# A change to a kernel

A Trainium2 kernel in Tile for eight cores. Each change is traced through the code before it is run; then its result is given, and at the end why.

## The inputs

From the reference program:

~~~python
D_MODEL = 2048
BATCH = 1
SEQ = 256
DEPTH = 1
CHUNK = 64
N_MEM = 256
MIX_WIDTH = D_MODEL
CONV_CH = MIX_WIDTH // 2
CONV_WIDTH = 31
SGU_CH = MIX_WIDTH - CONV_CH
SGU_GROUPS = 8
SGU_GROUP_DIM = SGU_CH // SGU_GROUPS
GMLP_CHUNK = 128
XA_HEADS = 4
XA_HEAD_DIM = D_MODEL // XA_HEADS
D_FF = 5632
MACARON_SCALE = 0.5
RMS_EPS = 1e-6
LN_EPS = 1e-5
kernel_name = "hybrid_conformer_conv_gmlp_macaron"
_drawn_inputs = setup_float32
def setup_float32(seed: int = 0) -> dict:
    key = jax.random.key(0)
    ks = jax.random.split(key, 32)
    L, D, F = DEPTH, D_MODEL, D_FF
    def nrm(k, shape, fan_in):
        return jax.random.normal(k, shape, jnp.float32) * (fan_in ** -0.5)
    def gain(k, shape):
        return 1.0 + 0.05 * jax.random.normal(k, shape, jnp.float32)
    def bias(k, shape, s=0.02):
        return s * jax.random.normal(k, shape, jnp.float32)
    return {
        "x": jax.random.normal(ks[0], (BATCH, SEQ, D), jnp.float32),
        "mem": jax.random.normal(ks[1], (BATCH, N_MEM, D), jnp.float32),
        "ffn1_norm": gain(ks[2], (L, D)),
        "ffn1_w_in": nrm(ks[3], (L, D, 2 * F), D),
        "ffn1_w_out": nrm(ks[4], (L, F, D), F),
        "mix_norm": gain(ks[5], (L, D)),
        "w_mix_in": nrm(ks[6], (L, D, 2 * CONV_CH + 2 * SGU_CH), D),
        "conv_w": nrm(ks[7], (L, CONV_WIDTH, CONV_CH), CONV_WIDTH),
        "conv_b": bias(ks[8], (L, CONV_CH)),
        "conv_ln_g": gain(ks[9], (L, CONV_CH)),
        "conv_ln_b": bias(ks[10], (L, CONV_CH)),
        "sgu_ln_g": gain(ks[11], (L, SGU_CH)),
        "sgu_ln_b": bias(ks[12], (L, SGU_CH)),
        "sgu_w": nrm(ks[13], (L, SGU_GROUPS, GMLP_CHUNK, GMLP_CHUNK), GMLP_CHUNK),
        "sgu_b": 1.0 + 0.1 * jax.random.normal(ks[14], (L, SGU_GROUPS, GMLP_CHUNK), jnp.float32),
        "out_norm_conv": gain(ks[15], (L, CONV_CH)),
        "out_norm_sgu": gain(ks[16], (L, SGU_CH)),
        "w_mix_out": nrm(ks[17], (L, MIX_WIDTH, D), MIX_WIDTH),
        "xattn_norm": gain(ks[18], (L, D)),
        "mem_norm": gain(ks[19], (L, D)),
        "w_q": nrm(ks[20], (L, D, D), D),
        "w_kv": nrm(ks[21], (L, D, 2 * D), D),
        "w_o": nrm(ks[22], (L, D, D), D),
        "ffn2_norm": gain(ks[23], (L, D)),
        "ffn2_w_in": nrm(ks[24], (L, D, 2 * F), D),
        "ffn2_w_out": nrm(ks[25], (L, F, D), F),
        "final_norm": gain(ks[26], (D,)),
    }
def setup_float32(seed=0):
    import zlib
    import numpy as np
    out = dict(_drawn_inputs(seed))
    spreads = {}
    factors = {'conv_b': 2.772,
     'conv_ln_b': 5.714,
     'sgu_ln_g': 3.541,
     'sgu_ln_b': 8.0,
     'xattn_norm': 8.0,
     'mem_norm': 8.0,
     'ffn2_norm': 3.941}
    for name, (base, spread) in spreads.items():
        noise = np.random.default_rng([zlib.crc32(name.encode()), seed]).standard_normal(out[name].shape)
        drawn = base * np.exp(spread * noise) if base else spread * noise
        out[name] = __import__('jax').numpy.asarray(drawn.astype(out[name].dtype))
    for name, factor in factors.items():
        out[name] = (out[name] * factor).astype(out[name].dtype)
    return out
def setup_inputs():
    return {k: jnp.asarray(v).astype(jnp.bfloat16) for k, v in setup_float32(0).items()}
~~~

## The kernel

This version passes the check below. Parts that the changes do not touch are left out, as marked.

~~~python
from contextlib import ExitStack, contextmanager
import concourse.bass as bass
import concourse.tile as tile
from concourse import mybir
from concourse.masks import make_identity
BF = mybir.dt.bfloat16
H = mybir.dt.float16
F32 = mybir.dt.float32
I32 = mybir.dt.int32
ALU = mybir.AluOpType
ACTF = mybir.ActivationFunctionType
AX = mybir.AxisListType
GROUPS = [list(range(8))]
ALL8 = ("core_a", "core_b", "hbm")
D = 2048
KT = 16
FPC = 704
RMS_EPS = 1e-6
LN_EPS = 1e-5
CUTS = [(0, 160), (160, 96)]
def input_shard_spec():
    v = (None, ALL8)
    return {
        "ffn1_w_out": (None, ALL8, None),
        "ffn2_w_out": (None, ALL8, None),
        "mix_norm": v,
        "xattn_norm": v,
        "ffn2_norm": v,
        "final_norm": (ALL8,),
        "conv_w": (None, None, ALL8),
        "conv_b": v,
        "conv_ln_g": v,
        "conv_ln_b": v,
        "sgu_ln_g": v,
        "sgu_ln_b": v,
        "sgu_w": (None, ALL8, None, None),
        "sgu_b": (None, ALL8, None),
        "out_norm_conv": v,
        "out_norm_sgu": v,
        "w_mix_out": (None, None, ALL8),
        "w_q": (None, None, ("core_a", "core_b")),
        "w_o": (None, None, ALL8),
    }
BEHIND = {
    "rs1_0": 6,
    "e2_0": 9.5,
    "e3_0": 5,
    "rs1_1": 4.5,
    "e4_0": 0,
    "e2_1": 1.5,
    "ek": 3,
    "e5_0": 0,
    "e3_1": 3,
    "e4_1": 3,
    "ev0": 0,
    "ev1": 3,
    "e6_0": 0,
    "e5_1": 6,
    "e7_0": 3.5,
    "e6_1": 4.5,
    "e7_1": 40,
}
class Plan:
    def __init__(self, dma):
        self.dma, self.on, self.gate, self.pe_end, self.end = dma, False, 0.0, 0.0, 0.0
        self.free = {"PE": 0.0, "ACT": 0.0, "DVE": 1.0, "Pool": 0.0}
        self.avail, self.arr = {}, {}
    def op(self, eng, name, args, kw):
        if not self.on:
            return
        aps = [a for a in list(args) + list(kw.values()) if hasattr(a, "shape") and hasattr(a, "name")]
        if not aps:
            return
        out = kw.get("out", aps[0])
        ins = [a for a in aps if a is not out]
        outs = [out] + [kw[k] for k in ("accum_out",) if k in kw]
        n = 1
        for d in out.shape[1:]:
            n *= d
        if eng == "PE":
            n = ins[-1].shape[-1] if name == "transpose" else n
            d = n * (0.0021 if ins[-1].dtype == F32 else 0.00052)
        elif eng == "ACT":
            d = 0.1 + n * 0.00083 + (0.09 if len(outs) > 1 else 0.0)
        elif eng == "DVE":
            if name in ("tensor_reduce", "reduce_max"):
                n = 1
                for e in ins[0].shape[1:]:
                    n *= e
            d = 0.07 + n * (0.0006 if out.dtype == H and n > 300 else 0.001)
        else:
            d = 0.55
        t = self.free[eng]
        for a in ins:
            t = max(t, self.avail.get(a.name, 0.0) + 0.13)
        t += d
        self.free[eng] = t
        for o in outs:
            self.avail[o.name] = t if eng != "PE" else t + 0.07
        if eng == "PE":
            self.pe_end = t
        self.end = max(self.end, t)
    def load(self, nm, dur):
        self.dma = max(self.dma, self.gate) + dur
        self.arr[nm] = self.dma + 1.8
    def send(self, nm, dur, src, dst):
        t = max(self.free["Pool"], self.avail.get(src.name, 0.0) + 0.1)
        self.free["Pool"] = t + 0.1
        self.gate = t + 1.0
        self.dma = max(self.dma, t + 0.5) + dur
        self.arr[nm] = self.avail[dst.name] = self.dma + 0.9
    def run(self, threads):
        live = []
        for prio, g in threads:
            wait, pe, tmin = next(g)
            live.append([tmin, prio, pe, g, None])
        now = 0.0
        while live:
            for x in live:
                if x[4] and all(n in self.arr for n in x[4]):
                    x[0], x[4] = max([x[0], now] + [self.arr[n] for n in x[4]]), None
            cand = [
                (max(x[0], self.free["PE"] if x[2] > 0.25 else 0.0), x[1], i) for i, x in enumerate(live) if not x[4]
            ]
            best = None
            for key, prio, i in sorted(cand):
                pe = live[i][2]
                if any(p < prio and live[j][2] > 0 and k < key + pe - 0.5 for k, p, j in cand if j != i):
                    continue
                best = i
                break
            if not cand:
                raise RuntimeError("the plan waits for " + repr([x[4] for x in live]))
            if best is None:
                best = min(cand)[2]
            x = live[best]
            self.end = self.pe_end = max(x[0], 0.0)
            try:
                wait, pe, tmin, *prio = next(x[3])
                now = max(now, x[0])
                x[0], x[2] = self.end if wait > 0.25 else self.pe_end, pe
                if isinstance(tmin, tuple):
                    x[4] = tmin
                else:
                    x[0] = max(x[0], tmin)
                if prio:
                    x[1] = prio[0]
            except StopIteration:
                live.pop(best)
class Eng:
    def __init__(self, eng, name, plan):
        self.eng, self.name, self.plan = eng, name, plan
    def __getattr__(self, attr):
        f = getattr(self.eng, attr)
        def call(*args, **kw):
            self.plan.op(self.name, attr, args, kw)
            return f(*args, **kw)
        return call
def kernel(tc, ins, outs):
    nc = tc.nc
    V, A, G, T, S = nc.vector, nc.scalar, nc.gpsimd, nc.tensor, nc.sync
    ET = mybir.EngineType
    pid_s = S.partition_id()
    pid_v = V.partition_id()
    M = Plan(11.7)
    V, A, G, T = Eng(V, "DVE", M), Eng(A, "ACT", M), Eng(G, "Pool", M), Eng(T, "PE", M)
    with ExitStack() as es:
        es.enter_context(nc.allow_non_contiguous_dma(reason="small vectors"))
        const = es.enter_context(tc.tile_pool(name="const", bufs=1))
        wpool = es.enter_context(tc.tile_pool(name="wpool", bufs=1))
        act = es.enter_context(tc.tile_pool(name="act", bufs=1))
        work = es.enter_context(tc.tile_pool(name="work", bufs=2))
        psA = es.enter_context(tc.tile_pool(name="psA", bufs=5, space=bass.MemoryType.PSUM))
        psB = es.enter_context(tc.tile_pool(name="psB", bufs=3, space=bass.MemoryType.PSUM))
        loads = []
        depth = [3]
        queue = []
        gate = [None]
        def after(i, on, why):
            tc.add_manual_dep(
                i.ins, on.ins.name, mybir.DependencyInfo(mybir.DependencyClass.Sync, mybir.DependencyReason.DATA), reason=why
            )
        def load(out, in_, nm=None):
            i = S.dma_start(out=out, in_=in_)
            if M.on:
                n = 1
                for d in in_.shape:
                    n *= d
                M.load(nm, n * 2 / 330e3 * (2 if in_.shape[-1] < 256 else 1))
            if gate[0] is not None:
                after(i, gate[0], "behind a send")
            elif len(loads) >= depth[0]:
                after(i, loads[-depth[0]], "pace loads")
            loads.append(i)
            return i
        vec1 = const.tile([16, 128], BF, name="vec1")
        S.dma_start(out=vec1[:], in_=ins["ffn1_norm"][0, :].rearrange("(k p) -> k p", p=128))
        xn_t = act.tile([128, 2, D], BF, name="xn", tag="natA")
        xn = [xn_t[:, 0, :], xn_t[:, 1, :]]
        load(xn[0], ins["x"][0, 0:128, :])
        idf = const.tile([128, 128], F32, name="idf")
        make_identity(nc, idf[:])
        idb = const.tile([128, 128], BF, name="idb")
        V.tensor_copy(out=idb[:], in_=idf[:])
        idh = const.tile([128, 128], H, name="idh")
        V.tensor_copy(out=idh[:], in_=idf[:])
        idq = const.tile([128, 128], H, name="idq")
        V.tensor_scalar(idq[:], idf[:], 0.25, None, ALU.mult)
        onesf = const.tile([128, 128], F32, name="onesf")
        V.memset(onesf[:], 1.0)
        onesb = const.tile([128, 128], BF, name="onesb")
        V.memset(onesb[:], 1.0)
        mhalf = const.tile([128, 2], F32, name="mhalf")
        V.memset(mhalf[:], -0.5)
        zero = const.tile([128, 1], F32, name="zero")
        V.memset(zero[:], 0.0)
        oD = const.tile([128, 2], BF, name="oD")
        V.memset(oD[:, 0:1], 1.0 / D)
        V.memset(oD[:, 1:2], 1.0 / 1024)
        vecs = const.tile([64, 128], BF, name="vecs")
        V.memset(vecs[:], 0.0)
        apad = const.tile([128, 30 + 256], H, name="apad")
        V.memset(apad[:, 0:30], 0.0)
        sel = const.tile([128, 64], F32, name="sel")
        V.tensor_scalar(sel[:], idf[:, bass.ds((pid_v % 2) * 64, 64)], 512.0, None, ALU.mult)
        gap = const.tile([1, 1], F32, name="gap")
        dummy = const.tile([128, 1], F32, name="dummy")
        SEG = [(0, 0, 256), (1, 0, 320), (0, 256, 448), (1, 320, 384)]
        OFF = [0, 256, 576, 1024]
        F0 = (0, 128, 320, 448, 576, 256)
        last_out = const.tile([128, D], BF, name="last_out")
        G.memset(last_out[64:128, :], 0.0)
        def ffn_loads(pre, w_in, w_out):
            wv = w_in[0].rearrange("(k p) f -> p k f", p=128)
            win, wout, todo = {}, {}, []
            def one_in(gu, c0, cn, off, kc):
                if kc not in win:
                    win[kc] = wpool.tile([128, 8, 1408], BF, name=f"{pre}win{kc}", tag=f"win{kc}")
                load(
                    win[kc][:, :, off : off + cn],
                    wv[:, kc * 8 : kc * 8 + 8, bass.ds(pid_s * FPC + (gu * 5632 + c0), cn)],
                    f"{pre}in{off}",
                )
            def one_out(k):
                kp = 128 if k < 5 else 64
                t = last_out if k == 5 else wpool.tile([128, D], BF, name=f"{pre}wout{k}", tag=f"wout{k}")
                load(t[:kp, :], w_out[0, F0[k] : F0[k] + kp, :], f"{pre}out{k}")
                wout[k] = t
            for (gu, c0, cn), off in zip(SEG, OFF):
                for kc in range(2):
                    todo.append(lambda gu=gu, c0=c0, cn=cn, off=off, kc=kc: one_in(gu, c0, cn, off, kc))
            for k in range(6):
                todo.append(lambda k=k: one_out(k))
            return win, wout, todo
        win1, wout1, todo = ffn_loads("f1", ins["ffn1_w_in"], ins["ffn1_w_out"])
        todo[0]()
        todo[1]()
        load(xn[1], ins["x"][0, 128:256, :])
        for f in todo[2:]:
            f()
        xs_own = []
        for h in range(2):
            t = const.tile([128, 256], BF, name=f"xso{h}")
            S.dma_start(out=t[:], in_=ins["x"][0, h * 128 : (h + 1) * 128, bass.ds(pid_s * 256, 256)])
            xs_own.append(t)
        wmi = wpool.tile([128, KT, 4, 128], BF, name="wmi")
        wmiv = ins["w_mix_in"][0].rearrange("(k p) f -> p k f", p=128)
        def q_mi(b, c):
            load(wmi[:, c * 8 : c * 8 + 8, b, :], wmiv[:, c * 8 : c * 8 + 8, bass.ds(pid_s * 128 + b * 1024, 128)], f"wmi{b}")
        wkvv = ins["w_kv"][0].rearrange("(k p) f -> p k f", p=128)
        def get(nm, shape, tag, dt=BF):
            if nm not in w:
                w[nm] = wpool.tile(shape, dt, name=nm, tag=tag)
            return w[nm]
        def q_16(nm, tag, v, c):
            load(get(nm, [128, KT, 256], tag)[:, c * 8 : c * 8 + 8, :], v[:, c * 8 : c * 8 + 8, :], nm)
        wmov = ins["w_mix_out"][0].rearrange("(k p) f -> p k f", p=128)
        def q_q(c):
            wqv = ins["w_q"][0].rearrange("(k p) f -> p k f", p=128)
            load(get(f"wq{c}", [128, 4, 512], f"wout{c}")[:], wqv[:, c * 4 : c * 4 + 4, :], "wq")
        wov = ins["w_o"][0].rearrange("(k p) f -> p k f", p=128)
        w = {}
        def two(fn, *a, need=None):
            for c in range(2):
                queue.append((need, lambda c=c: fn(*a, c)))
        def q_mem(h):
            load(memn[:, h, :], ins["mem"][0, h * 128 : (h + 1) * 128, :], f"mem{h}")
        memn = act.tile([128, 2, D], BF, name="memn", tag="natA")
        for c in range(2):
            q_mi(1, c)
        q_mem(0)
        depth[0] = 2
        flags = set()
        two(q_mi, 0)
        queue.append((None, lambda: q_mem(1)))
        two(q_mi, 3)
        two(q_mi, 2)
        two(q_16, "wk", "wk0", wkvv[:, :, bass.ds(pid_s * 256, 256)])
        two(q_16, "wmo", "wk1", wmov)
        two(q_16, "wv", "win0", wkvv[:, :, bass.ds(pid_s * 256 + 2048, 256)], need="inB")
        for c in range(4):
            queue.append(("outB", lambda c=c: q_q(c)))
        two(q_16, "wo", "wk0", wov, need="K")
        vT = const.tile([128, 64], F32, name="vT")
        row = {}
        def gcol(nm, i):
            return vT[:, row[nm] + i : row[nm] + i + 1]
        def rpow(out, ms):
            p, n = ms.shape
            G.tensor_tensor(out, ms, mhalf[0:p, 0:n], ALU.pow)
        def transpose_q(src, gT, dst, h, q):
            pt = psB.tile([128, 4, 128], BF, name="npt", tag="s")
            for j in range(4):
                T.transpose(pt[:, j, :], src[:, (q * 4 + j) * 128 : (q * 4 + j + 1) * 128], idb[:])
            if q % 2 == 0:
                gb = gT[:, q * 4 : q * 4 + 4].unsqueeze(2).to_broadcast([128, 4, 128])
                V.tensor_tensor(dst[:, q * 4 : q * 4 + 4, h * 128 : (h + 1) * 128], pt[:], gb, ALU.mult)
            else:
                for j in range(4):
                    k = q * 4 + j
                    A.activation(dst[:, k, h * 128 : (h + 1) * 128], pt[:, j, :], ACTF.Copy, scale=gT[:, k : k + 1])
        def transpose_g(src, gT, dst, h):
            for q in range(4):
                transpose_q(src, gT, dst, h, q)
        def row_ss(src, r):
            jk = work.tile([128, D], BF, name="nxs", tag="big")
            ss = work.tile([128, 1], F32, name="nss")
            A.activation(jk[:], src, ACTF.Square, scale=D**-0.5, accum_out=ss[:])
            V.tensor_scalar(ss[:], ss[:], RMS_EPS, None, ALU.add)
            rpow(r, ss[:])
# ... lines 331 to 334 left out
        def phase(stream, bufs):
            for nm, (shape, tag) in bufs.items():
                ex[nm] = (work if tag == "big" else act).tile(shape, H, name=nm, tag=tag)
            with tc.collective(
                replica_groups=GROUPS, shared_outs=[ex[n][:] for n in bufs], sems=len(bufs), stream=stream
            ) as c:
                sem.update(zip(bufs, c.sems))
                cur[:] = c, set(bufs), stream
                yield
        def send(nm, src, last, pattern, delta, n):
# ... lines 345 to 359 left out
            while M.dma < end - 0.8:
                j = [j for j, (need, f) in enumerate(queue) if need is None or need in flags]
                if not j:
                    break
# ... lines 364 to 368 left out
        def flush(n):
            for i in range(n):
                if queue:
                    queue.pop(0)[1]()
        def gather(nm, src, last, delta):
            send(nm, src, last, {"repeat": "R p f -> S p R f"}, delta, src.shape[1])
        def a2a(nm, src, last, delta):
            send(nm, src, last, {"rearrange": "R p S f -> S p R f"}, delta, src.shape[2])
        def await_(*nms):
            yield (0, 0, nms)
        def in_mm(win, xk, ps, off):
            for k in range(KT):
                T.matmul(ps, win[k // 8][:, k % 8, off : off + 128], xk(k), start=(k == 0), stop=(k == KT - 1))
        def off_g(f):
            return f * 128 if f < 2 else 640 + (f - 2) * 128
        def off_u(f):
            return 256 + f * 128 if f < 2 else 1024 + (f - 2) * 128
        def new_hid():
            hid = work.tile([128, 6, 128], H, name="hid")
            V.memset(hid[64:128, 5, :], 0.0)
            return hid
        def hid_evac(hid, f, gp, up, Rb):
            n = 128 if f < 5 else 64
            g = work.tile([128, 128], F32, name="ff_g", tag="w512", bufs=8)
            V.tensor_tensor(g[:n, :], gp, Rb[:n, :], ALU.mult)
            u = work.tile([128, 128], F32, name="ff_u", tag="w512", bufs=8)
            V.tensor_tensor(u[:n, :], up, Rb[:n, :], ALU.mult)
            th = work.tile([128, 128], F32, name="ff_th", tag="w512", bufs=8)
            A.activation(th[:n, :], g[:n, :], ACTF.Tanh, scale=0.5)
            V.tensor_tensor(u[:n, :], g[:n, :], u[:n, :], ALU.mult)
            V.scalar_tensor_tensor(hid[:n, f, :], th[:n, :], 1.0, u[:n, :], ALU.add, ALU.mult)
        def ffn_tile(win, xk, Rb, hid, f):
            ps = psA.tile([128, 2, 128], F32, name="ffps", tag="a")
            if f < 5:
                in_mm(win, xk, ps[:, 0, :], off_g(f))
                in_mm(win, xk, ps[:, 1, :], off_u(f))
                hid_evac(hid, f, ps[:, 0, :], ps[:, 1, :], Rb)
            else:
                in_mm(win, xk, ps[:, 0, :], 512)
                hid_evac(hid, f, ps[64:128, 0, :], ps[0:64, 0, :], Rb)
        def sum8(nm, stop):
            ps = psB.tile([128, 2, 128], F32, name="s8ps", tag="s")
            for R in range(8):
                T.matmul(ps[:].rearrange("p c t -> p (c t)"), idq[:], ex[nm][:, R, :], start=(R == 0), stop=(stop and R == 7))
            return ps
        def x_pay(x, gname):
            pay = work.tile([128, 258], H, name="xpay", tag="pay", bufs=3)
            sq = work.tile([128, 2, 128], BF, name="xsq", tag="w512", bufs=8)
            A.activation(sq[:], x[:], ACTF.Square)
            for c in range(2):
                V.tensor_scalar(pay[:, c * 128 : c * 128 + 128], x[:, c, :], gcol(gname, c), None, ALU.mult)
            return pay, sq
        def x_send(pay, sq, nm):
            ps = psB.tile([128, 1], F32, name="ssps", tag="s")
            for c in range(2):
                T.matmul(ps[:], sq[:, c, :], oD[:, 0:1], start=(c == 0), stop=(c == 1))
            last = V.tensor_scalar(pay[:, 256:258].bitcast(F32), ps[:], RMS_EPS / 8, None, ALU.add)
            gather(nm, pay[:], last, 0.9)
        def recv_stat(nm, c0, n):
            st = work.tile([128, n], F32, name=f"rst{n}")
            v = ex[nm][:, :, c0 : c0 + 2 * n].bitcast(F32).rearrange("p r s -> p s r")
            V.tensor_reduce(out=st[:], in_=v, axis=AX.X, op=ALU.add)
            return st
        def row_diag(cols, n):
            dg = work.tile([128, 2, 128], F32, name="bdg", tag="w1k", bufs=5)
            for i in range(n):
                V.tensor_scalar(dg[:, i, :], idf[:], cols[:, i : i + 1], None, ALU.mult)
            return dg
        def spread(dg, n):
            ps = psB.tile([128, 2, 128], F32, name="bps", tag="s")
            T.matmul(ps[:, 0:n, :], onesf[:], dg[:, 0:n, :], start=True, stop=True)
            return ps
        def bcast_rows(cols, n):
            return spread(row_diag(cols, n), n)
        def recv_x(nm):
            st = recv_stat(nm, 256, 1)
            r = work.tile([128, 1], F32, name="rx")
            rpow(r[:], st[:])
            e = ex[nm]
            def xk(k):
                return e[:, k // 2, (k % 2) * 128 : (k % 2) * 128 + 128]
            return xk, r
        def rb_of(r):
            ps = bcast_rows(r, 1)
            Rb = work.tile([128, 128], F32, name="Rb")
            A.copy(Rb[:], ps[:, 0, :])
            return Rb
        x1, x2, x3, x3n, Rx, hid1 = {}, {}, {}, {}, {}, {}
        xT = act.tile([128, KT, 256], H, name="xT", tag="xT")
        g1T = const.tile([128, 16], F32, name="g1T")
        gch = const.tile([128, 1], F32, name="gch")
        diag = const.tile([128, 31, 128], BF, name="diag")
        sbias = const.tile([128, 128], F32, name="sbias")
        swT = const.tile([128, 128], BF, name="swT")
        kown = const.tile([128, 4, 256], H, name="kown")
        Bt = const.tile([128, 8, 256], H, name="Bt")
        def xk1(h):
            return lambda k: xT[:, k, h * 128 : (h + 1) * 128]
        def small_loads():
# ... lines 468 to 482 left out
            def bload(nm, src, n):
                t = const.tile([128, n], BF, name=nm)
                G.dma_start(out=t[:], in_=src.partition_broadcast(128))
                w[nm] = t
            w["sw"] = const.tile([128, 128], BF, name="sw")
            G.dma_start(out=w["sw"][:], in_=ins["sgu_w"][0, 0, :, :])
            for nm, src in [("cb", ins["conv_b"][:, :]), ("sb", ins["sgu_b"][0, :, :])]:
                w[nm] = const.tile([128, 128], BF, name=nm)
# ... lines 491 to 496 left out
        def late_consts():
            pv = psB.tile([128, 64], BF, name="pv", tag="s")
            T.transpose(pv[:], vecs[:], idb[0:64, 0:64])
            V.tensor_copy(out=vT[:], in_=pv[:])
            V.tensor_scalar(gch[:], gcol("gconv", 0), 0.5, None, ALU.mult)
            psw = psB.tile([128, 128], BF, name="psw", tag="s")
            T.transpose(psw[:], w["sw"][:], idb[:])
            V.tensor_copy(out=swT[:], in_=psw[:])
            V.memset(swT[64:128, 0:64], 0.0)
        def sgu_bias():
            pb = psB.tile([128, 128], F32, name="psb", tag="s")
            T.matmul(pb[:], onesb[:], w["sb"][:], start=True, stop=False)
            T.matmul(pb[:], w["slb"][:], swT[:], start=False, stop=True)
            V.tensor_copy(out=sbias[:], in_=pb[:])
        def diags(a, b):
            for k in range(a, b):
                V.tensor_scalar(diag[:, k, :], idb[:], gcol("convw", k), 0.5, ALU.mult, ALU.mult)
        def ffn1_start():
            pv1 = psB.tile([128, 16], BF, name="pv1", tag="s")
            T.transpose(pv1[:], vec1[:], idb[0:16, 0:16])
            V.tensor_copy(out=g1T[:], in_=pv1[:])
            rr = work.tile([128, 2], F32, name="xrr")
            for h in range(2):
                hid1[h] = new_hid()
            ps = {}
            def gates(h, fs):
                for f in fs:
                    ps[h, f] = psA.tile([128, 2, 128], F32, name="ffps", tag="a")
                    in_mm(win1, xk1(h), ps[h, f][:, 0, :], off_g(f))
            def ups(h, fs):
                for f in fs:
                    in_mm(win1, xk1(h), ps[h, f][:, 1, :], off_u(f))
                    hid_evac(hid1[h], f, ps[h, f][:, 0, :], ps[h, f][:, 1, :], Rx[h])
            transpose_g(xn[0], g1T, xT, 0)
            row_ss(xn[0], rr[:, 0:1])
            gates(0, (0, 1))
            transpose_g(xn[1], g1T, xT, 1)
            row_ss(xn[1], rr[:, 1:2])
            small_loads()
            gates(1, (0, 1))
            for h in range(2):
                Rx[h] = rb_of(rr[:, h : h + 1])
            ups(0, (0, 1))
            ups(1, (0, 1))
            gates(0, (2, 3, 4))
            ffn_tile(win1, xk1(0), Rx[0], hid1[0], 5)
            ups(0, (2, 3, 4))
            late_consts()
        def out_first():
            snd = work.tile([128, 16, 128], H, name="rs_send", tag="big")
            ps = []
            for k in range(6):
                yield (0, 1.0, (2.3, 2.3, 4.0, 5.7, 7.8, 8.6)[k])
                if k == 0:
                    ps = [psA.tile([128, 4, 128], F32, name="fops", tag="a") for q in range(4)]
                for ct in range(16):
                    T.matmul(ps[ct // 4][:, ct % 4, :], wout1[k][:, ct * 128 : ct * 128 + 128], hid1[0][:, k, :], start=(k == 0 and ct % 4 == 0), stop=(k == 5 and ct % 4 == 3))
                diags(k * 4, k * 4 + 4)
            last = []
            for q in range(4):
                cp = A.copy if q % 2 == 0 else V.tensor_copy
                last.append(cp(snd[:, q * 4 : q * 4 + 4, :], ps[q][:]))
            a2a("rs1_0", snd[:].rearrange("p (s c) t -> p s (c t)", s=8), last[3], 0)
            yield from chain(0)
        def second():
            for f in (2, 3, 4, 5):
                ps = psA.tile([128, 2, 128], F32, name="ffps", tag="a")
                for i in range(2 if f < 5 else 1):
                    off = 512 if f == 5 else (off_g, off_u)[i](f)
                    for k in range(KT):
                        if k % 8 == 0:
                            yield (0, 0.5, 0)
                        T.matmul(ps[:, i, :], win1[k // 8][:, k % 8, off : off + 128], xk1(1)(k), start=(k == 0), stop=(k == KT - 1))
                yield (1.0, 0, 0)
                if f < 5:
                    hid_evac(hid1[1], f, ps[:, 0, :], ps[:, 1, :], Rx[1])
                else:
                    hid_evac(hid1[1], f, ps[64:128, 0, :], ps[0:64, 0, :], Rx[1])
                yield (0, 0, 0)
                if f == 3:
                    diags(24, 31)
                    sgu_bias()
                if 2 < f < 5:
                    mem_ss(0, f * 2 - 6, f * 2 - 4)
            A.activation(dummy[:], zero[:], ACTF.Gelu)
            flags.add("inB")
            M.arr["inB"] = 0.0
            snd = work.tile([128, 16, 128], H, name="rs_send", tag="big")
            for q in range(4):
                ps = psA.tile([128, 4, 128], F32, name="fops", tag="a")
                for c in range(4):
                    yield (0, 0.4, 0)
                    for k in range(6):
                        T.matmul(ps[:, c, :], wout1[k][:, (q * 4 + c) * 128 : (q * 4 + c + 1) * 128], hid1[1][:, k, :], start=(k == 0), stop=(k == 5))
                yield (1.0, 0, 0)
                last = A.copy(snd[:, q * 4 : q * 4 + 4, :], ps[:])
                mem_ss(1, q, q + 1)
            flags.add("outB")
            M.arr["outB"] = 0.0
            a2a("rs1_1", snd[:].rearrange("p (s c) t -> p s (c t)", s=8), last, 0)
            yield from chain(1)
        mixst = {}
        def chain(h):
            yield from await_(f"rs1_{h}")
            yield (0, 1.1, 0, 0.5 if h else 0)
            ps = sum8(f"rs1_{h}", False)
            for c in range(2):
                T.matmul(ps[:, c, :], xs_own[h][:, c * 128 : (c + 1) * 128], idb[:], start=False, stop=(c == 1))
            x = act.tile([128, 2, 128], F32, name=f"x1_{h}", tag=f"x{h}", bufs=2)
# ... lines 606 to 612 left out
            pg = psA.tile([128, 2, 128], F32, name="mig", tag="a")
# ... lines 614 to 620 left out
            t = work.tile([128, 2, 128], F32, name="mi_t", tag="w1k", bufs=5)
            for b in (1, 0):
                V.tensor_tensor(t[:, b, :], pg[:, b, :], Rb[:], ALU.mult)
            th = work.tile([128, 128], F32, name="mi_th", tag="w512", bufs=8)
            A.activation(th[:], t[:, 1, :], ACTF.Tanh, scale=0.5)
            V.scalar_tensor_tensor(apad[:, 30 + h * 128 : 30 + h * 128 + 128], th[:], 1.0, t[:, 0, :], ALU.add, ALU.mult)
            st = work.tile([128, 4], F32, name="mi_st")
            yield (1.5, 0.5, 0)
            pc = psB.tile([128, 128], F32, name="cps", tag="s")
# ... lines 630 to 634 left out
            cs = work.tile([128, 128], F32, name="mi_cs")
            A.activation(cs[:], pc[:], ACTF.Identity, accum_out=st[:, 0:1])
            jk2 = work.tile([128, 128], F32, name="mi_jk", tag="w512", bufs=8)
            A.activation(jk2[:], cs[:], ACTF.Square, accum_out=st[:, 1:2])
            yield from await_("wmi3")
            yield (0, 0.5, M.arr["wmi3"])
            pu = psA.tile([128, 2, 128], F32, name="miu", tag="a")
# ... lines 642 to 645 left out
            vs = work.tile([128, 128], F32, name="mi_vs")
            A.activation(vs[:], pu[:, 0, :], ACTF.Gelu, scale=r[:], accum_out=st[:, 2:3])
            jk = work.tile([128, 128], F32, name="mi_jk", tag="w512", bufs=8)
            last = A.activation(jk[:], vs[:], ACTF.Square, accum_out=st[:, 3:4])
            if h == 1:
                yield from await_("after p1")
            gather(f"e3_{h}", st[:].bitcast(H), last, 2.6)
            cg = work.tile([128, 128], F32, name="mi_cg", tag="w512", bufs=8)
# ... lines 654 to 656 left out
            mv = work.tile([128, 2, 2], F32, name="mm_mv")
            V.tensor_scalar(mv[:].rearrange("p a b -> p (a b)"), s4[:], 1.0 / 1024, None, ALU.mult)
            mu = mv[:, :, 0]
            var = work.tile([128, 2], F32, name="mm_var")
            V.scalar_tensor_tensor(var[:], mu, -1.0, mu, ALU.mult, ALU.mult)
            V.scalar_tensor_tensor(var[:], mv[:, :, 1], LN_EPS, var[:], ALU.add, ALU.add)
            rs = work.tile([128, 2], F32, name="mm_rs")
            rpow(rs[:], var[:])
            pay = work.tile([128, 260], H, name="ypay", tag="pay", bufs=3)
            vb = work.tile([128, 128], H, name="mm_vb", tag="w512", bufs=8)
            V.tensor_scalar(vb[:], vs[:], mv[:, 1, 0:1], rs[:, 1:2], ALU.subtract, ALU.mult)
            yield from await_("wmi2")
            for k in range(KT):
                if k % 8 == 0:
                    yield (0, 0.5, 0)
                T.matmul(pu[:, 1, :], wmi[:, k, 2, :], xk(k), start=(k == 0), stop=(k == KT - 1))
            us = work.tile([128, 128], F32, name="mi_us")
# ... lines 674 to 676 left out
            nm_ = work.tile([128, 1], F32, name="mm_nm")
            V.scalar_tensor_tensor(nm_[:], mv[:, 0, 0:1], -1.0, rs[:, 0:1], ALU.mult, ALU.mult)
            z = work.tile([128, 128], F32, name="mm_z", tag="w512", bufs=8)
            V.scalar_tensor_tensor(z[:], w["clg"][:], nm_[:], w["clb"][:], ALU.mult, ALU.add)
            V.scalar_tensor_tensor(z[:], cg[:], rs[:, 0:1], z[:], ALU.mult, ALU.add)
            th = work.tile([128, 128], F32, name="mm_th", tag="w512", bufs=8)
            A.activation(th[:], z[:], ACTF.Tanh, scale=0.5)
            y2 = work.tile([128, 128], H, name="mm_y2", tag="w512", bufs=8)
            V.scalar_tensor_tensor(y2[:], th[:], 1.0, z[:], ALU.add, ALU.mult)
            sst = work.tile([128, 2], F32, name="mm_ss")
            jk = work.tile([128, 128], F32, name="mi_jk", tag="w512", bufs=8)
            A.activation(jk[:], y2[:], ACTF.Square, scale=0.5 / 32, accum_out=sst[:, 0:1])
            yield (0, 0.2, 0)
            pm = psB.tile([128, 128], F32, name="mmps", tag="s")
            T.matmul(pm[:], vb[:], swT[:], start=True, stop=True)
            yb = work.tile([128, 128], F32, name="mm_yb", tag="w512", bufs=8)
            V.scalar_tensor_tensor(yb[:], pm[:], gcol("slg", 0), sbias[:], ALU.mult, ALU.add)
            V.tensor_tensor(yb[:], yb[:], us[:], ALU.mult)
            sq = work.tile([128, 128], BF, name="mm_sq", tag="w512", bufs=8)
# ... lines 696 to 700 left out
            pss = psB.tile([128, 1], F32, name="ssps", tag="s")
            T.matmul(pss[:], sq[:], oD[:, 1:2], start=True, stop=True)
            pt = psB.tile([128, 128], H, name="mmpt", tag="s")
# ... lines 704 to 707 left out
            gather(f"e4_{h}", pay[:], last, 1.4)
            yield from await_("wmo")
            yield (0, 0.5, max(M.arr[f"e4_{h}"], M.arr["wmo"]))
            e = ex[f"e4_{h}"]
            st = recv_stat(f"e4_{h}", 256, 2)
            r = work.tile([128, 2], F32, name="mo_r")
            rpow(r[:], st[:])
            ps = [psA.tile([128, 2, 128], F32, name="mops", tag="a") for b in range(2)]
            x = act.tile([128, 2, 128], F32, name=f"x2_{h}", tag=f"x{h}", bufs=2)
            t = work.tile([128, 2, 2, 128], F32, name="mo_t", tag="w2k")
            for b in range(2):
                for c in range(2):
# ... lines 720 to 723 left out
                    if (c, b) == (0, 1):
                        pb = bcast_rows(r, 2)
                        Rb = work.tile([128, 2, 128], F32, name="mo_Rb", tag="w1k", bufs=5)
# ... lines 727 to 731 left out
            x2[h] = x
            pay, sq = x_pay(x, "xattn")
            yield (3.6, 0.1, ("after p1",))
            x_send(pay, sq, f"e5_{h}")
            yield from await_("wq")
            yield (0.5, 0.5, max(M.arr[f"e5_{h}"] + 0.5, M.arr["wq"]))
            nm = f"e5_{h}"
            e = ex[nm]
            xq = work.tile([128, KT, 64], H, name="xq", tag="w2k")
            src = e[:, :, 0:256].rearrange("p r (j t) -> p r j t", j=2)
            for j in range(2):
                V.tensor_copy(out=xq[:].rearrange("p (r j) t -> p r j t", j=2)[:, :, j, :], in_=src[:, :, j, bass.ds((pid_v % 2) * 64, 64)])
            st = recv_stat(nm, 256, 1)
            psq = psA.tile([128, 4, 64], F32, name="atq", tag="a")
            for dt in range(4):
                if dt:
                    yield (0, 0.5, 0)
                for k in range(KT):
                    T.matmul(psq[:, dt, :], w[f"wq{k // 4}"][:, k % 4, dt * 128 : dt * 128 + 128], xq[:, k, :], start=(k == 0), stop=(k == KT - 1))
            flags.add(f"q{h}")
            if h == 1:
                flush(2)
            ps1 = psB.tile([64, 1], F32, name="atp1", tag="s")
            T.matmul(ps1[:], sel[:], st[:], start=True, stop=True)
            qT = work.tile([128, 4, 64], H, name="qT", tag="w512", bufs=8)
            V.tensor_copy(out=qT[:], in_=psq[:])
            yield (1.0, 0.4, ("kown",))
            pss = psB.tile([64, 256], F32, name="atps", tag="s")
            for dt in range(4):
                T.matmul(pss[:], qT[:, dt, :], kown[:, dt, :], start=(dt == 0), stop=(dt == 3))
            r = work.tile([64, 1], F32, name="at_r")
            V.tensor_copy(out=r[:], in_=ps1[:])
            rpow(r[:], r[:])
            mx = work.tile([64, 1], F32, name="at_mx")
            V.reduce_max(out=mx[:], in_=pss[:], axis=AX.X)
            nb = work.tile([64, 1], F32, name="at_nb")
            V.tensor_scalar(nb[:], mx[:], r[:], -1.0, ALU.mult, ALU.mult)
            ee = work.tile([64, 256], F32, name="at_e", tag="w1k", bufs=5)
            sm = work.tile([64, 1], F32, name="at_sm")
            A.activation(ee[:], pss[:], ACTF.Exp, bias=nb[:], scale=r[:], accum_out=sm[:])
            rc = work.tile([64, 1], F32, name="at_rc")
            V.reciprocal(out=rc[:], in_=sm[:])
            P = work.tile([64, 256], H, name="at_P", tag="w512", bufs=8)
            V.tensor_scalar(P[:], ee[:], rc[:], None, ALU.mult)
            yield (2.3, 0.2, 0)
            pt = psB.tile([128, 2, 64], H, name="atpt", tag="s")
            for mt in range(2):
                T.transpose(pt[:, mt, :], P[:, mt * 128 : mt * 128 + 128], idh[0:64, 0:64])
            pay = work.tile([128, 128], H, name="ppay", tag="pay", bufs=3)
            last = V.tensor_copy(out=pay[:], in_=pt[:].rearrange("p a b -> p (a b)"))
            gather(f"e6_{h}", pay[:], last, 1.0)
            yield (0, 1.1, M.arr[f"e6_{h}"])
            if h == 0:
                yield from await_("B")
            e = ex[f"e6_{h}"][:].rearrange("p (hh tq) (mt t) -> p hh tq mt t", tq=2, mt=2)
            ps = psA.tile([128, 2, 128], F32, name="aops", tag="a")
            for c in range(2):
                i = 0
                for hh in range(4):
                    for mt in range(2):
                        T.matmul(ps[:, c, :], Bt[:, hh * 2 + mt, c * 128 : c * 128 + 128], e[:, hh, :, mt, :], start=(i == 0), stop=(i == 7))
                        i += 1
            x = act.tile([128, 2, 128], F32, name=f"x3_{h}", tag=f"x{h}", bufs=2)
            V.tensor_tensor(x[:], ps[:], x2[h][:], ALU.add)
            x3[h] = x
            pay, sq = x_pay(x, "ffn2")
            yield (1.2, 0.2, ("after p2",) if h == 1 else 0)
            x_send(pay, sq, f"e7_{h}")
            pt = psB.tile([128, 2, 128], F32, name="x3p", tag="s")
            for c in range(2):
                T.transpose(pt[:, c, :], x[:, c, :], idf[:])
            t = act.tile([128, 256], F32, name=f"x3n_{h}")
            A.copy(t[:], pt[:].rearrange("p c t -> p (c t)"))
            x3n[h] = t
            yield (0, 0.1, M.arr[f"e7_{h}"] + 0.3, 5 + h)
            xk, r = recv_x(f"e7_{h}")
            hid = new_hid()
            for f in (0, 1, 5, 2, 3, 4):
                need = f"f2in{256 if f < 2 else 576 if f == 5 else 1024}"
                yield from await_(need)
                ps = psA.tile([128, 2, 128], F32, name="ffps", tag="a")
                for i in range(2 if f < 5 else 1):
                    off = 512 if f == 5 else (off_g, off_u)[i](f)
                    for k in range(KT):
                        if k % 8 == 0:
                            yield (0, 0.5, 0)
                        T.matmul(ps[:, i, :], win2[k // 8][:, k % 8, off : off + 128], xk(k), start=(k == 0), stop=(k == KT - 1))
                if f == 0:
                    Rb2 = rb_of(r)
                yield (1.0, 0, 0)
                if f < 5:
                    hid_evac(hid, f, ps[:, 0, :], ps[:, 1, :], Rb2)
                else:
                    hid_evac(hid, f, ps[64:128, 0, :], ps[0:64, 0, :], Rb2)
            if h == 1:
                yield from finish_cut(hid)
                return
            snd = work.tile([128, D], H, name="rs_send", tag="big")
            yield from await_("f2out3")
            for q in (0, 2):
                yield (0.2, 1.6, M.arr["f2out3"])
                ps = [psA.tile([128, 512], F32, name="fops2", tag="a") for g in range(2)]
                order = [(k, g) for k in (0, 1, 5, 2, 3, 4) for g in range(2)]
                if q:
                    order.sort(key=lambda kg: kg[1])
                for i, (k, g) in enumerate(order):
                    if i == 6:
                        yield (0.2, 1.6, 0)
                    c = (q + g) * 512
                    T.matmul(ps[g][:], hid[:, k, :], wout2[k][:, c : c + 512], start=(k == 0), stop=(k == 4))
                    if k == 4:
                        last = A.copy(snd[:, c : c + 512], ps[g][:])
            yield (0, 0, 0)
            a2a(f"rs2_{h}", snd[:].rearrange("p (s c) -> p s c", s=8), last, 1.1)
            yield (0, 0, M.arr[f"rs2_{h}"])
            ps = sum8(f"rs2_{h}", True)
            x4 = work.tile([128, 256], F32, name="x4", tag="w1k", bufs=5)
            V.tensor_tensor(x4[:], ps[:].rearrange("p c t -> p (c t)"), x3n[h][:], ALU.add)
            pay = work.tile([128, 258], H, name="fpay", tag="pay", bufs=3)
            jk = work.tile([128, 256], BF, name="fjk", tag="w512", bufs=8)
            ss = work.tile([128, 1], F32, name="fss")
            A.activation(jk[:], x4[:], ACTF.Square, scale=D**-0.5, accum_out=ss[:])
            V.tensor_tensor(pay[:, 0:256], x4[:], w["gfin"][:], ALU.mult)
            last = V.tensor_scalar(pay[:, 256:258].bitcast(F32), ss[:], RMS_EPS / 8, None, ALU.add)
            gather(f"e9_{h}", pay[:], last, 3.0)
            yield (0, 0, M.arr[f"e9_{h}"])
            st = recv_stat(f"e9_{h}", 256, 1)
            r = work.tile([128, 1], F32, name="fr")
            rpow(r[:], st[:])
            o = work.tile([128, 8, 256], BF, name="fo", tag="big")
            V.tensor_scalar(o[:], ex[f"e9_{h}"][:, :, 0:256], r[:], None, ALU.mult)
            S.dma_start(out=outs[0][0, h * 128 : (h + 1) * 128, :], in_=o[:].rearrange("p r c -> p (r c)"))
        def finish_cut(hid):
            snd = work.tile([128, D], H, name="rs_send", tag="big")
            yield from await_("f2out3")
            yield (0.2, 4.0, M.arr["f2out3"])
            for j, (c0, n) in enumerate(CUTS):
                if j:
                    yield (0, 2.4, 0)
                part = snd[:, c0 * 8 : (c0 + n) * 8].rearrange("p (s c) -> p s c", s=8)
                per = 512 // n
                groups = [(g, min(8, g + per)) for g in range(0, 8, per)]
                ps = [psA.tile([128, b - a, n], F32, name="fops2", tag="a") for a, b in groups]
                order = [(k, g) for k in (0, 1, 5, 2, 3, 4) for g in range(len(groups))]
                if j:
                    order.sort(key=lambda kg: kg[1])
                for i, (k, g) in enumerate(order):
                    a, b = groups[g]
                    rhs = wout2[k][:].rearrange("p (s c) -> p s c", s=8)[:, a:b, c0 : c0 + n]
                    T.matmul(ps[g][:], hid[:, k, :], rhs, start=(k == 0), stop=(k == 4))
                    if j and k == 4 and g < len(groups) - 1:
                        A.copy(part[:, a:b, :], ps[g][:])
                if j:
                    m = (a + b) // 2
                    V.tensor_copy(out=part[:, a:m, :], in_=ps[-1][:, 0 : m - a, :])
                    last = A.copy(part[:, m:b, :], ps[-1][:, m - a : b - a, :])
                else:
                    for g, (a, b) in enumerate(groups):
                        last = (A.copy, V.tensor_copy)[g % 2](part[:, a:b, :], ps[g][:])
                a2a("rs2_1" + "ab"[j], part, last, 0)
            ss = work.tile([128, 2], F32, name="fss2")
            for j, (c0, n) in enumerate(CUTS):
                c = "ab"[j]
                yield (0, 0, M.arr[f"rs2_1{c}"])
                ps = psB.tile([128, n], F32, name="s8ps", tag="s")
                for R in range(8):
                    T.matmul(ps[:], idq[:], ex[f"rs2_1{c}"][:, R, :], start=(R == 0), stop=(R == 7))
                x4 = work.tile([128, n], F32, name=f"x4{c}", tag="w1k", bufs=5)
                V.tensor_tensor(x4[:], ps[:], x3n[1][:, c0 : c0 + n], ALU.add)
                pay = work.tile([128, n + 2 * j], H, name="fpay", tag="pay", bufs=3)
                jk = work.tile([128, n], BF, name="fjk", tag="w512", bufs=8)
# ... lines 903 to 910 left out
            r = work.tile([128, 1], F32, name="fr")
            rpow(r[:], st[:])
            o = work.tile([128, 8, 256], BF, name="fo", tag="big")
# ... lines 914 to 918 left out
        def kv_mm(wk_, ps, dt, c):
            for k in range(c * 4, c * 4 + 4):
                T.matmul(ps[:, dt, :], wk_[:, k, dt * 128 : dt * 128 + 128], w["memT"][:, k, :], start=(k == 0), stop=(k == KT - 1))
        msm = const.tile([128, 2, 4], F32, name="msm")
        def mem_ss(h, a, b):
            for q in range(a, b):
                jk = work.tile([128, 512], BF, name="msq", tag="w1k", bufs=5)
                A.activation(jk[:], memn[:, h, q * 512 : q * 512 + 512], ACTF.Square, scale=D**-0.5, accum_out=msm[:, h, q : q + 1])
        def memory():
            yield (0, 0, 13.0)
            yield from await_("inB")
            memT = act.tile([128, KT, 256], H, name="memT", tag="xT")
            w["memT"] = memT
            w["rm"] = work.tile([128, 2], F32, name="mrr")
            for q in range(8):
                if q == 4:
                    yield from await_("mem1")
                yield (0.3, 0.28, 0)
                transpose_q(memn[:, q // 4, :], vT[:, row["mem"] : row["mem"] + 16], memT, q // 4, q % 4)
            yield from await_("outB")
            V.tensor_reduce(out=w["rm"][:], in_=msm[:], axis=AX.X, op=ALU.add)
            V.tensor_scalar(w["rm"][:], w["rm"][:], RMS_EPS, None, ALU.add)
            rpow(w["rm"][:], w["rm"][:])
            yield (1.0, 0, 0)
            dg = row_diag(w["rm"], 2)
            yield (1.0, 0.6, 0)
            pb = spread(dg, 2)
            w["Rm"] = Rm = work.tile([128, 256], F32, name="Rm", tag="Rm", bufs=1)
            A.copy(Rm[:], pb[:].rearrange("p a t -> p (a t)"))
            M.arr["Rm"] = 0.0
            yield (0, 0, ("wk",), 1.5)
            yield from kv(0)
            yield from await_("ek")
            h2 = (pid_v // 2) * 2
            V.tensor_copy(out=kown[:].rearrange("p (a b) m -> p a (b m)", a=2), in_=ex["ek"][:, bass.ds(h2, 2), :])
            M.arr["kown"] = M.end
        def values():
            yield (0, 0, 16.0)
            yield from await_("wv", "Rm")
            yield from kv(1)
            yield from make_B()
        def kv(b):
            t = work.tile([128, 2, 256], H, name="kvt")
            if b == 0:
                ps = psA.tile([128, 2, 256], F32, name="kvps", tag="a")
            for dt in range(2):
                if b == 1:
                    ps = psA.tile([128, 2, 256], F32, name="kvps", tag="a")
                for c in range(4):
                    yield (0, 0.53, 0)
                    kv_mm(w["wk" if b == 0 else "wv"], ps, dt, c)
                if b == 1:
                    if dt == 1:
                        flags.add("V")
                    last = V.tensor_tensor(t[:, dt, :], ps[:, dt, :], w["Rm"][:], ALU.mult)
                    yield from await_("after p1")
                    gather(f"ev{dt}", t[:, dt, :], last, 0)
            if b == 0:
                flags.add("K")
                last = V.tensor_tensor(t[:], ps[:], w["Rm"][:].unsqueeze(1).to_broadcast([128, 2, 256]), ALU.mult)
                yield from await_("after p1")
                gather("ek", t[:].rearrange("p d m -> p (d m)"), last, 1.3)
        def make_B():
            yield from await_("ev0", "ev1", "wo")
            yield (0, 1.0, max(M.arr["ev0"], M.arr["ev1"], M.arr["wo"]))
            for hh in range(4):
                ps = psA.tile([128, 2, 256], F32, name="Bps", tag="a")
                for mt in range(2):
                    i = 0
                    for R in (2 * hh, 2 * hh + 1):
                        for dt in range(2):
                            T.matmul(ps[:, mt, :], ex[f"ev{dt}"][:, R, mt * 128 : mt * 128 + 128], w["wo"][:, R * 2 + dt, :], start=(i == 0), stop=(i == 3))
                            i += 1
                A.copy(Bt[:, hh * 2 : hh * 2 + 2, :], ps[:])
                if hh < 3:
                    yield (0, 1.0, 0)
            M.arr["B"] = M.end
            flags.add("B")
        SCHED = [
            ("p1", {
                "rs1_0": ([128, 8, 256], "s0"),
                "rs1_1": ([128, 8, 256], "s1"),
                "e2_0": ([128, 8, 258], "s2"),
                "e2_1": ([128, 8, 258], "s3"),
                "e3_0": ([128, 8, 8], "t0"),
                "e4_0": ([128, 8, 260], "s4"),
            }),
            ("p2", {
                "e3_1": ([128, 8, 8], "t1"),
                "ek": ([128, 8, 512], "natA"),
                "ev0": ([128, 8, 256], "big"),
                "ev1": ([128, 8, 256], "big"),
                "e5_0": ([128, 8, 258], "s5"),
                "e4_1": ([128, 8, 260], "s0"),
                "e6_0": ([128, 8, 128], "u0"),
                "e5_1": ([128, 8, 258], "s1"),
                "e7_0": ([128, 8, 258], "s2"),
                "e6_1": ([128, 8, 128], "u1"),
            }),
            ("p3", {
                "e7_1": ([128, 8, 258], "s3"),
                "rs2_0": ([128, 8, 256], "s4"),
                "e9_0": ([128, 8, 258], "s5"),
                "rs2_1a": ([128, 8, CUTS[0][1]], "s0"),
                "rs2_1b": ([128, 8, CUTS[1][1]], "s1"),
                "e9_1a": ([128, 8, CUTS[0][1]], "natA"),
                "e9_1b": ([128, 8, CUTS[1][1] + 2], "u0"),
            }),
        ]
        open_ctx = []
        def ensure(nm):
            while nm not in ex:
                if open_ctx:
                    open_ctx.pop().__exit__(None, None, None)
                stream, bufs = SCHED.pop(0)
                c = phase(stream, bufs)
                c.__enter__()
                open_ctx.append(c)
        win2, wout2, todo2 = ffn_loads("f2", ins["ffn2_w_in"], ins["ffn2_w_out"])
        queue += [(("V", "inB")[i % 2], f) for i, f in enumerate(todo2[:8])] + [("q1" if k < 4 else "outB", f) for k, f in enumerate(todo2[8:])]
        with tc.manual_schedule():
            ffn1_start()
            M.on, M.free["PE"], M.free["DVE"] = True, 2.2, 3.0
            M.run([(0, out_first()), (2, second()), (1, memory()), (2.5, values())])
            open_ctx.pop().__exit__(None, None, None)
~~~

## The check

Each version is built for the chip and then run in the instruction-level simulator with its race detector on. The run must end, and the outputs must be finite and agree with the reference within bounds. A version can fail by a data race, a semaphore race, a deadlock, NaN or inf, wrong values, a read of memory that it has not written, or a refusal by the build. The simulator fills memory that was never written with NaN and refuses most reads of bytes that still belong to an earlier tile. Tile gives a tile its slot at its first write; tiles of one tag take their slots in the order in which the code first writes them, while other ready work may be reordered; a deadlock over slots is found when the kernel is built.

## Change 1, to the kernel above

~~~diff
--- before.py
+++ after.py
@@ -50,7 +50,7 @@
     "e2_1": 1.5,
     "ek": 3,
     "e5_0": 0,
-    "e3_1": 3,
+    "e3_1": 0,
     "e4_1": 3,
     "ev0": 0,
     "ev1": 3,
@@ -239,7 +239,7 @@
                 load(
                     win[kc][:, :, off : off + cn],
                     wv[:, kc * 8 : kc * 8 + 8, bass.ds(pid_s * FPC + (gu * 5632 + c0), cn)],
-                    f"{pre}in{off}",
+                    f"{pre}in{off}_{kc}",
                 )
             def one_out(k):
                 kp = 128 if k < 5 else 64
@@ -808,7 +808,7 @@
             hid = new_hid()
             for f in (0, 1, 5, 2, 3, 4):
                 need = f"f2in{256 if f < 2 else 576 if f == 5 else 1024}"
-                yield from await_(need)
+                yield from await_(need + "_0", need + "_1")
                 ps = psA.tile([128, 2, 128], F32, name="ffps", tag="a")
                 for i in range(2 if f < 5 else 1):
                     off = 512 if f == 5 else (off_g, off_u)[i](f)
@@ -1039,5 +1039,5 @@
         with tc.manual_schedule():
             ffn1_start()
             M.on, M.free["PE"], M.free["DVE"] = True, 2.2, 3.0
-            M.run([(0, out_first()), (2, second()), (1, memory()), (2.5, values())])
+            M.run([(0, out_first()), (2, second()), (1, memory()), (1.7, values())])
             open_ctx.pop().__exit__(None, None, None)
~~~

### Trace

1. Hunks in order.
 - `"e3_1": 3` becomes 0 in `BEHIND`, the table naming the load time placed behind each send. It touches where loads sit on the sync queue.
 - In `one_in` the plan name of a load becomes `{pre}in{off}_{kc}`; tile, slice and DRAM source are unchanged.
 - The FFN2 loop now awaits `need + "_0"` and `need + "_1"`.
 - `values()` gets priority 1.7 in place of 2.5.
 No shape, pool, tag, bank or operand changes.

2. Do the new names exist? `OFF = [0, 256, 576, 1024]` and `for kc in range(2)` give f2in0_0 through f2in1024_1. The loop asks 256 for f=0,1, 576 for f=5 and 1024 for f=2,3,4, each with _0 and _1. All six are produced. FFN1 loads run before `M.on`, so their names never enter `M.arr`. "inB" and "outB" are separate entries. No printed reader keeps the old spelling; the omitted lines of `send` cannot be checked.

3. Does the awaited name cover every byte read? The queue entries alternate `("V", "inB")[i % 2]`: even i is kc=0 behind V, odd i is kc=1 behind inB. So kc=1 loads may be issued long before kc=0. Under the old name, the kc=1 load alone satisfied the await, although `win2[0]` might not exist yet. The new pair requires both. For f=0 the gate columns lie in segment 0 and the up columns in segment 256; within one kc both have the same need and 0 precedes 256 in the list. For f=5, columns 512..639 span segments 256 and 576, and 576 comes after. For f=2, gate at 640 and up at 1024 are covered likewise. This hunk tightens the order.

4. Can the stronger await block for ever? `run` raises if no thread is ready. Chain 0 reaches FFN2 after sending e7_0 and may wait for f2in256_0. That load needs V, set in `kv(1)` at dt=1 before ev1 is sent. Chain 1 continues independently to `x_send(pay, sq, "e7_1")`, whose await is "after p2", and the p2 list ends with e6_1 and contains nothing that chain 0 sends after e7_0. The entry `"e7_1": 40` allows 40 us. FFN2 weights take 2048*1408*2 = 5.77 MB and 704*2048*2 = 2.88 MB, about 26 us at 330 GB/s. By then V, inB, q1 and outB are all set, so the remaining loads fit. No circle is visible.

5. Win slots: the kc=0 FFN2 tile has tag win0, used before it by `wv`. Its load is still gated by V, after the last `kv_mm` reading wv. The kc=1 tile is gated by inB, after `second` finished with win1. Release order is as before.

6. Priority 1.7: which threads lie between 1.7 and 2.5? Only `second`, at 2. `values` first waits for "wv" and "Rm"; Rm is set after `await_("outB")`, and outB is flagged after the last output matmul of `second`. What remains of `second` is the rs1_1 send and `await_` with pe 0, after which chain(1) yields priority 0.5. `memory` moves to 1.5, still ahead of 1.7; the chains drop to 5 and 6 in FFN2. By the printed lines the relative order hardly changes; the yields left out may set other priorities.

7. Removing 3 us of loads behind e3_1: is something awaited left half issued? Names wk, wv, wo and wmo each cover two loads, and "wq" covers four. `M.arr` is filled by the first, so an await could pass between halves. A missed half would mean a KeyError for `w["wq1"]` or a matmul over unwritten columns of wo. wk, wmo and wv stand ahead of wq in the queue, and windows rs1_0, e2_0, e3_0, rs1_1, e2_1 total 26.5 us. wq is 4 loads of 1.6 us; wo is 2 of 1.6 us. After e3_1, windows of 3 (ek, e4_1, ev1) and 6 (e5_1) remain. B needs ev1 sent, so ev1's window falls before the reader of wo. Each 3 us window usually takes a pair of 1.6 us loads. The exact cut depends on `while M.dma < end - 0.8`, whose `end` is left out, so a split pair is possible but not shown.

8. Do the shifted loads break hardware order? Tile adds the semaphores for each load and reader, and the manual edge behind a send points to an instruction already issued. The Trainium skill's DMA page says only a completion semaphore orders a reader behind a transfer; the reader's dependency on the tile supplies that wait. No race follows.

9. Weighing: no certain fault. The riskiest place is a weight whose pair shares one name after the shift of step 7; step 3 closes the FFN2 pair, where the split was by design, through `await_(need + "_0", need + "_1")`. The forecast is a pass, with a residual risk of a load emitted after its reader.

Verdict before the run: it passes the check (chance of passing: 76 in 100).

### Result

The version passed the check.

## Why change 1 passed

A near version read memory that it had not written, or went out of bounds:

~~~text
concourse.bass_interp.WorkerFailure: Worker process crashed during simulation: 1 (exit code 1), 2 (exit code 1), 3 (exit code 1), 4 (exit code 1), 5 (exit code 1), 6 (exit code 1), 7 (exit code 1), 8 (exit code 1)
Worker 1 raised RuntimeError: Attempt to read data for sbuf tensor f2win1_1549 (id: 182) accessed memory that's potentially conflicting with
- f1win1_154 (line 238, id: 24)
(The other workers' errors are in this exception's `raised`, and on stderr.)
~~~

From that version to this one:

~~~diff
--- before.py
+++ after.py
@@ -240,5 +240,5 @@
                     win[kc][:, :, off : off + cn],
                     wv[:, kc * 8 : kc * 8 + 8, bass.ds(pid_s * FPC + (gu * 5632 + c0), cn)],
-                    f"{pre}in{off}",
+                    f"{pre}in{off}_{kc}",
                 )
             def one_out(k):
@@ -809,5 +809,5 @@
             for f in (0, 1, 5, 2, 3, 4):
                 need = f"f2in{256 if f < 2 else 576 if f == 5 else 1024}"
-                yield from await_(need)
+                yield from await_(need + "_0", need + "_1")
                 ps = psA.tile([128, 2, 128], F32, name="ffps", tag="a")
                 for i in range(2 if f < 5 else 1):
~~~

The risky place is the FFN2 input projection. `one_in` issues two loads per column slice, kc 0 and kc 1, and the matmuls read both tiles through `win2[k // 8]` with k from 0 to 15. In the near version both loads report one name, so `await_(need)` is met by the first to be issued. The plan then lets the reader be emitted before the other half's load. Tile takes dependencies from the code's order, so that read does not wait for a load written after it.

The near run shows this: f2win1, the kc 1 tile, was read where bytes still belonged to f1win1, the previous tile of tag win1. So kc 1 of a slice was the missing half. The message names neither slice nor matmul; likely "V" was set before that kc 1 load left the queue, so its kc 0 partner went first.

Here `f"{pre}in{off}_{kc}"` and `await_(need + "_0", need + "_1")` hold the reader until both loads are in the program. The rule is the code's: `run` resumes a thread only when all awaited names are in `self.arr`.

The kernel before the change used the shared name too and passed; the near version differs from it in the 3 us window behind `e3_1` and in the priority of `values()`, so likely one or both of these had put both halves out in time. That is chance of the plan, not a guard.

On a chip. No chip run of this version is shown, and a pass in the simulator leaves that open.

The trace in hindsight. Step 3 decided it: the paired names make the reader require both loads. It illustrated the danger with "the kc=1 load alone satisfied the await"; the code allows that, but the near run showed the other direction, with kc 1 missing.

Step 7 is incomplete in "windows of 3 (ek, e4_1, ev1) and 6 (e5_1) remain": e7_0 with 3.5, e6_1 with 4.5 and e7_1 with 40 remain too. Its sum of 26.5 and its 1.6 us loads recount correctly (524288 bytes at 330e3 per us). Step 5's "still gated by V" is too strong: `flush(2)` in chain 1 runs the two front entries of the queue through `queue.pop(0)[1]()` without looking at `need`, so the flag does not hold a load that it takes.

Step 7's "usually takes a pair" is a guess over left-out lines of `send`, and step 3's order within one kc also rests on that unseen pick. The pass settles, in the simulator, the doubts over split wq and wo pairs for this plan, and step 4's circle.

To carry over. When a planner decides from load names where a reader is emitted, check that the awaited names are all met only once every load the reader needs is in the program, above all when the halves wait on different flags and a change moves the loads in time.
